# A change to a kernel

A Trainium2 kernel in raw Bass. Each change is traced through the code before it is run; then its result is given, and at the end why.

## The inputs

From the reference program:

~~~python
D_MODEL = 1024
BATCH = 1
SEQ = 512
DEPTH = 2
GRID_W = 64
CTX_LEN = 256
D_MIX = D_MODEL
GROUP_W = D_MIX // 4
HEAD_DIM = 64
NA_HEADS = GROUP_W // HEAD_DIM
NA_WIN_ROWS = 8
NA_WIN_COLS = 16
CONV_CH = GROUP_W
CONV_K = 31
GQA_Q_HEADS = GROUP_W // HEAD_DIM
GQA_KV_HEADS = GQA_Q_HEADS // 2
DIFF_HEADS = 4
DIFF_QK_DIM = GROUP_W // (2 * DIFF_HEADS)
DIFF_V_DIM = 2 * DIFF_QK_DIM
N_EXPERTS = 16
D_EXPERT = D_MODEL
EC_CAPACITY_FACTOR = 2
Q_BLOCK = 128
ROPE_BASE = 10000.0
EPS = 1e-6
IN_SPLITS = (
    NA_HEADS * HEAD_DIM, NA_HEADS * HEAD_DIM, NA_HEADS * HEAD_DIM,
    2 * CONV_CH,
    GQA_Q_HEADS * HEAD_DIM, GQA_KV_HEADS * HEAD_DIM, GQA_KV_HEADS * HEAD_DIM,
    2 * DIFF_HEADS * DIFF_QK_DIM, 2 * DIFF_HEADS * DIFF_QK_DIM, DIFF_HEADS * DIFF_V_DIM,
)
D_IN = sum(IN_SPLITS)
IN_OFFSETS = tuple(int(v) for v in np.cumsum(IN_SPLITS)[:-1])
kernel_name = "hybrid_parallel_group_diffusion_block"
~~~

The reference program's inputs, by name, type and shape:

~~~text
x: float32 [1, 512, 1024]
c: float32 [1, 1024]
ctx: float32 [1, 256, 1024]
c_ctx: float32 [1024]
norm1_g: float32 [2, 1024]
w_mod: float32 [2, 1024, 6144]
b_mod: float32 [2, 6144]
w_in: float32 [2, 1024, 2560]
na_rpb: float32 [2, 4, 15, 31]
conv_dw_w: float32 [2, 31, 256]
conv_dw_b: float32 [2, 256]
conv_ln_g: float32 [2, 256]
conv_ln_b: float32 [2, 256]
conv_pw_w: float32 [2, 256, 256]
conv_pw_b: float32 [2, 256]
gqa_qn_g: float32 [2, 64]
gqa_kn_g: float32 [2, 64]
diff_lq1: float32 [2, 32]
diff_lk1: float32 [2, 32]
diff_lq2: float32 [2, 32]
diff_lk2: float32 [2, 32]
diff_norm_g: float32 [2, 64]
w_out: float32 [2, 1024, 1024]
norm2_g: float32 [2, 1024]
w_router: float32 [2, 1024, 16]
w_gate: float32 [2, 16, 1024, 1024]
w_up: float32 [2, 16, 1024, 1024]
w_down: float32 [2, 16, 1024, 1024]
final_g: float32 [1024]
~~~

## The kernel

This version passes the check below. Parts that the changes do not touch are left out, as marked.

~~~python
from contextlib import ExitStack
import math
import numpy as np
# ... lines 4 to 9 stand in the diff
P = 128
D = 1024
KD = D // P
LAT, CTX = 512, 256
TOK = LAT + CTX
TL, TC = LAT // P, CTX // P
LAYERS = 2
GRID_W, ROWS = 64, LAT // 64
# ... lines 18 to 20 left out
HD = 64
DQ = 32
E = 16
CAP_L, CAP_C = 2 * LAT // E, 2 * CTX // E
# ... lines 25 to 30 left out
PAIRS = E // 2
LAM_INIT = [0.8 - 0.6 * math.exp(-0.3 * l) for l in range(LAYERS)]
NEG = -1.0e30
SMALL = {}
_at = 0
for _name, _n in (("router", KD * E), ("b_mod", 96), ("norm1", 16), ("norm2", 16), ("taps", 2 * TAPS), ("dw_b", 2), ("ln_g", 2),
                  ("ln_b", 2), ("pw_b", 2), ("qn", 1), ("kn", 1), ("dn", 1), ("lam", 4 * DQ),
                  ("final", KD)):
    SMALL[_name] = (_at, _at + _n)
    _at += _n
SMALL_N = _at
# ... lines 42 to 48 stand in the diff
QK_AT = 0
V_AT = QK_AT + 11 * TOK
WORK_AT = V_AT + 6 * 640
ZW = TOK + 4 * HALO
ACCW = ZW - 2 * HALO
# ... lines 54 to 58 left out
TA_AT = TAB_AT + 4 * LAT
TB_AT = TA_AT + TOK
BIAS_DR = 14
BT_AT = WORK_AT
EX_AT = BT_AT + 4 * BIAS_DR * GRID_W
PT_AT = EX_AT + 3 * TOK
# ... lines 65 to 70 stand in the diff
YL_AT = 13056
# ... lines 72 to 88 stand in the diff
    ctx = ExitStack()
    with ctx:
        def sb(name, shape):
            return ctx.enter_context(nc.sbuf_tensor(name, shape, F32))
        ring = sb("ring", [P, RING, KD, BLK])
        h = sb("h", [P, KD, TOK])
        u = sb("u", [P, KD, TOK])
        arena = sb("arena", [P, ARENA])
        small = sb("small", [P, LAYERS, SMALL_N])
        const = sb("const", [P, CONST_N])
        cond = sb("cond", [P, KD, 2])
        cond_t = sb("cond_t", [P, KD, 2])
        cond_w = sb("cond_w", [P, KD, 32])
        mod = sb("mod", [P, LAYERS, 48, 2])
        gain = sb("gain", [P, 2, KD, 2])
        lam = sb("lam", [P, 4])
        qn_s = sb("qn_s", [P, 2])
# ... lines 106 to 115 stand in the diff
            if len(shape) == 2:
                v = v.rearrange("p (a b) -> p a b", b=shape[1])
            if len(shape) == 3:
                v = v.rearrange("p (a b c) -> p a b c", b=shape[1], c=shape[2])
            return v
        def sm(l, name):
            lo, hi = SMALL[name]
            return small[:, l, lo:hi]
        def cst(name, parts=P):
            lo, hi = CONST[name]
            return const[0:parts, lo:hi]
        psf = ps[:, :, :].rearrange("p b n -> p (b n)")
# ... lines 128 to 136 left out
        hn_tmp = [tmp[0], tmp[1], view(ACC_AT, TOK)]
        rope_tmp = [view(ACC_AT + TOK + i * LAT, LAT) for i in range(2)]
        bt = view(BT_AT, 4, BIAS_DR * GRID_W)
        ex = view(EX_AT, 3, TOK)
        pt = view(PT_AT, TOK)
        qst = view(QST_AT, 16, P)
# ... lines 143 to 160 stand in the diff
        used = [ctx.enter_context(nc.semaphore(f"used{s}")) for s in range(RING)]
        names = ("loaded x_loaded stored cond_tanh cond_done mod_mm mod_cp mod_pk mod_ev self0 gain_done lam_dot lam_exp fin_mm fin_sq "
                 "fin_root fin_rinv fin_out").split()
        sig = {n: ctx.enter_context(nc.semaphore(n)) for n in names}
        SINCE = {}
# ... lines 166 to 179 stand in the diff
                "t_dve": (12, 12), "t_act": (12, 0), "o_mm": (12, 12), "o_ev": (12, 12), "y_mm": (2, 2), "y_ev": (2, 2),
                "self": (24, 20)}
        at_sem = {n: ctx.enter_context(nc.semaphore("at_" + n)) for n in ATTN}
        def attn_since(l, kind):
            done = (0, 0) if (l, kind) == (0, "lat") else (TL, 0) if kind == "ctx" else (TL, TC)
            return {n: done[0] * x + done[1] * y for n, (x, y) in ATTN.items()}
        for l in range(LAYERS):
            for n in per_layer:
                sig[n, l] = ctx.enter_context(nc.semaphore(f"{n}_{l}"))
        def parts_of(l, second=False):
            both = [(0, LAT, 0), (LAT, CTX, 1)]
# ... lines 191 to 206 left out
        T_TILES = [("nq", 0, 0, 0), ("nq", 0, 1, 1), ("k", 0, 2, 2), ("k", 0, 3, 3),
# ... lines 208 to 252 left out
        AHEAD = 3
# ... lines 254 to 292 left out
        def _(pe):
# ... lines 294 to 342 left out
            for l in range(LAYERS):
# ... lines 344 to 349 left out
                nt = nv = 0
                pc = parts_of(0)[:2 - l]
                now = None
                for step in P_STEPS:
# ... lines 354 to 361 left out
                    elif what == "t":
                        kind, _, ct, _ = T_TILES[step[1]]
# ... lines 364 to 460 left out
                for kind in kinds(l):
# ... lines 462 to 474 left out
                    def tile(it, first=False, last=False):
# ... lines 476 to 490 left out
                        for i in range(12):
# ... lines 492 to 495 left out
                            src = ex[:, last_score[i] % AHEAD, :]
# ... lines 497 to 541 left out
                if l == 0:
                    pe.wait_ge(sig["mod_ev"], MOD_C + RING * TC)
# ... lines 544 to 548 left out
                pe.wait_ge(sig["c_y", l], since("c_y", l) + 1)
# ... lines 550 to 575 left out
                nt = TL + (TC if l == 0 else 0)
# ... lines 577 to 584 left out
                mm.then_inc(sig["r_grp", l], 1)
                pe.wait_ge(sig["r_cpy", l], since("r_cpy", l) + 1)
# ... lines 587 to 591 left out
                for x in range(2 * nt):
                    if x == UT_FIRST:
                        pe.wait_ge(sig["r_aff", l], since("r_aff", l) + 1)
                        for t in range(nt):
                            mm = pe.transpose(ps[0:E, t // 4, P * (t % 4):P * (t % 4) + P], lg[:, t, :], cst("ident"))
                        mm.then_inc(sig["r_tr", l], 1)
                    if x >= 2:
                        pe.wait_ge(sig["ut_ev", l], since("ut_ev", l) + x - 1)
                    for y in range(4):
# ... lines 601 to 630 stand in the diff
                def block_products(i, bank, cols, stationary, w):
                    for k in range(KD):
                        for c in range(2):
                            if i < 2:
                                mm = pe.matmul(ps[64 * c:64 * c + 64, bank, cols:cols + 256], stationary(k, i),
# ... lines 636 to 639 left out
                                mm = pe.matmul(ps[g:g + 32, bank, cols:cols + 256], stationary(k, 2 + e),
                                               w[e][:, k, 256 * c:256 * c + 256], start=k == 0, stop=k == KD - 1,
                                               tile_position=(0, g))
                        if k == 1:
# ... lines 644 to 660 stand in the diff
                        def transpose_h(i):
                            pe.wait_ge(sig["e_h", l], pp * (2 * NI) + NI * half_p + i + 1)
                            for q in range(4):
                                mm = pe.transpose(ps[:, 2 * i, P * q:P * q + P], h_tok[i][:, P * q:P * q + P], cst("ident"))
                            mm.then_inc(sig["e_ht"], 1)
                        for x in range(4):
                            half, gu = x // 2, x % 2
                            w = []
                            for e in range(2):
# ... lines 670 to 672 left out
                                mm.then_inc(sig["e_gu", l], 1)
# ... lines 674 to 677 left out
                            if both:
                                if x == 0:
                                    pe.wait_ge(sig["e_acc", l], pp * 16 + half_p * 8)
# ... lines 681 to 684 left out
                        for dh in range(2):
                            w = []
                            for i in range(NI):
# ... lines 688 to 692 left out
                                mm.then_inc(sig["e_dn", l], 1)
                                dn += 1
                                count = pp * (2 * DN) + DN * half_p + dn
                                if i == 2:
                                    held = [(n0 + 8 + 2 * dh + e, sig["e_dn", l], count) for e in range(2)]
                                elif not both:
                                    held = [(n, sig["e_dn", l], count)]
                                if dn == 1:
# ... lines 701 to 713 stand in the diff
                                pe.matmul(ps[:, 4 + dt % 2, 0:CTX], yc[:, P * dt:P * dt + P], s_ctx, start=True, stop=True)
                            pe.matmul(ps[:, 6 + dt % 2, :], yl[:, P * dt:P * dt + P], s_lat, start=True,
                                      stop=True).then_inc(sig["e_sc", l], 1)
            for k in range(KD):
                pe.wait_ge(sig["fin_sq"], k + 1)
                pe.matmul(ps[:, 0, :], cst("ones_d"), ex[:, k % 2, 0:LAT], start=k == 0,
                          stop=k == KD - 1).then_inc(sig["fin_mm"], 1)
        @block.scalar
        def _(act):
            act.wait_ge(sig["loaded"], 48)
            act.activation(cond_t[:], cond[:], ACT.Tanh, scale=0.5).then_inc(sig["cond_tanh"], 1)
            def norm(which, l, parts):
                for k in range(KD):
# ... lines 727 to 730 left out
                    elif l:
                        act.wait_ge(sig["e_acc", l - 1], 8 * (PAIRS - 1) + k + 1)
# ... lines 733 to 735 left out
                act.activation(ex[:, 2, 0:t1], bank2(0, t1), ACT.Sqrt, bias=cst("eps")).then_inc(sig[which + "_root", l], 1)
# ... lines 737 to 742 left out
            for l in range(LAYERS):
# ... lines 744 to 749 left out
                nt = nv = 0
                pc = parts_of(0)[:2 - l]
                wc = pc[-1][0] + pc[-1][1]
                for step in P_STEPS:
                    what = step[0]
                    if what == "t":
                        kind, _, _, dst = T_TILES[step[1]]
                        wd = t_width(l, kind)
                        src = bank2(2 * (nt % 2), wd)
                        act.wait_ge(sig["t_mm", l], since("t_mm", l) + nt + 1)
# ... lines 760 to 763 left out
                        else:
                            scale = {"nq": HD ** -0.5, "dq": DQ ** -0.5}.get(kind, 1.0)
# ... lines 766 to 768 left out
                    elif what == "v":
                        _, _, cn, v0 = V_COLS[step[1]]
                        act.wait_ge(sig["v_mm", l], since("v_mm", l) + nv + 1)
                        act.activation(val[:, step[2], v0:v0 + cn], ps[:, 4 + nv % 2, 0:cn],
                                       ACT.Copy).then_inc(sig["v_ev", l], 1)
# ... lines 774 to 781 left out
                    elif what == "c_var":
                        act.wait_ge(sig["c_var", l], since("c_var", l) + 1)
                        act.activation(tmp[2][:, 0:wc], bank2(6, wc), ACT.Sqrt,
                                       bias=cst("eps")).then_inc(sig["c_root", l], 1)
# ... lines 786 to 797 left out
                    elif what == "hn_sq":
                        i = step[1]
                        wd = t_width(l, HN[i][1])
                        act.activation(hn_tmp[i][:, 0:wd], qk[:, HN[i][0], 0:wd], ACT.Square).then_inc(sig["hn_sq", l], 1)
                    elif what == "hn":
                        i = step[1]
                        wd = t_width(l, HN[i][1])
                        act.wait_ge(sig["hn_mm", l], since("hn_mm", l) + i + 1)
                        act.activation(hn_tmp[i][:, 0:wd], bank2(HN_BANK[i], wd), ACT.Sqrt,
                                       bias=cst("eps")).then_inc(sig["hn_root", l], 1)
                act.wait_ge(sig["v_mm", l], since("v_mm", l) + nv)
                act.activation(u[:, 2:4, 0:wc], conv_y[:, :, 0:wc], ACT.Copy).then_inc(sig["c_y", l], 1)
                for kind in kinds(l):
                    s, s0 = at_sem, attn_since(l, kind)
                    lat = kind == "lat"
                    k0, kn, trips = (0, TOK, TL) if lat else (LAT, CTX, TC)
                    def outputs(it):
                        base = it * P + k0
                        act.wait_ge(s["y_mm"], it * 2 + (s0["y_mm"] + 1))
                        act.activation(u[:, 4:8, bass.ds(base, P)], ps[:, 2, :].rearrange("p (a b) -> p a b", b=P),
                                       ACT.Copy).then_inc(s["y_ev"], 1)
                        act.wait_ge(s["y_mm"], it * 2 + (s0["y_mm"] + 2))
                        act.activation(u[:, 0:2, bass.ds(base, P)],
                                       ps[:, 3 if lat else 5, 0:CTX].rearrange("p (a b) -> p a b", b=P),
                                       ACT.Copy).then_inc(s["y_ev"], 1)
                    def tile(it, first=False, last=False):
                        def exp(j, ahead=0):
                            act.wait_ge(s["s_max"], it * 16 + (16 * ahead + s0["s_max"] + nth(j)))
                            src = ex[:, j % AHEAD, 0:kn] if (lat and j >= NA0) else bank2(2 * (j % AHEAD), kn)
                            act.activation(ex[:, j % AHEAD, 0:kn], src, ACT.Exp, bias=negmax[:, j:j + 1],
                                           accum_out=sums[:, j:j + 1]).then_inc(s["s_exp"], 1)
                        if first:
                            for j in EARLY.values():
                                exp(j)
                        else:
                            outputs(it - 1)
                        late = []
                        for i in range(12):
                            if lat:
                                act.wait_ge(s["t_mm"], it * 24 + (s0["t_mm"] + 2 * i + 2))
                                act.activation(pt[:, LAT:TOK], ps[:, 7, 0:CTX], ACT.Copy).then_inc(s["t_act"], 1)
                            for j in late:
                                exp(j)
                            new = new_scores(i)
                            early = 0 if i + 1 in DIFF else 1
                            for j in new[:early]:
                                exp(j)
                            if i in EARLY and not last:
                                exp(EARLY[i], 1)
                            late = new[early:]
                        assert not late
# ... lines 849 to 858 left out
                for i in range(2):
                    act.wait_ge(sig["dn_mm", l], since("dn_mm", l) + i + 1)
                    act.activation(ex[:, i, 0:wc], bank2(2 * i, wc), ACT.Sqrt, bias=cst("eps")).then_inc(sig["dn_root", l], 1)
                act.wait_ge(sig["dn_done", l], since("dn_done", l) + 2)
                norm("n2", l, parts_of(l, True))
                nt = TL + (TC if l == 0 else 0)
                act.wait_ge(sig["r_cp", l], since("r_cp", l) + 1)
                act.activation(lg[:, 0:nt, :], lg[:, 0:nt, :], ACT.Exp).then_inc(sig["r_exp", l], 1)
# ... lines 867 to 883 stand in the diff
                take_gather(0, 0)
                with act.Fori(0, PAIRS // 2) as pp:
                    for half_p in range(2):
                        def tanh(i):
                            if i < 2:
                                act.wait_ge(sig["e_gu", l], pp * 16 + 8 * half_p + 5 + i)
                            else:
                                act.wait_ge(sig["e_cgu"], pp * 8 + 4 * half_p + 3)
                            act.activation(h_tok[i], ps[:, 2 * i, :], ACT.Tanh, scale=0.5).then_inc(sig["e_tanh", l], 1)
                        def h_transposed(i):
                            act.wait_ge(sig["e_ht"], pp * (2 * NI) + (l * 3 * PAIRS + NI * half_p + i + 1))
                            for c in range(2):
                                dst = he[i].rearrange("p (b c q) t -> p b c q t", b=2, c=2)[:, :, c, :, :]
                                src = ps[:, 2 * i, :].rearrange("p (b q c t) -> p b q c t", b=2, q=2, c=2)[:, :, :, c, :]
                                last = act.activation(dst, src, ACT.Copy)
                            last.then_inc(sig["e_hev"], 1)
                        def take_y(dh, i):
                            act.wait_ge(sig["e_dn", l], pp * (2 * DN) + DN * half_p + (DN // 2) * dh + i + 1)
                            act.wait_ge(sig["e_sc", l], pp * 16 + 8 * half_p)
# ... lines 903 to 907 left out
                            last.then_inc(sig["e_y", l], 1)
                        for i in range(NI):
                            if i == 2:
                                h_transposed(0)
                            tanh(i)
                        if not both:
                            h_transposed(0)
# ... lines 915 to 926 stand in the diff
                    act.wait_ge(sig["fin_mm"], k - 1)
                act.activation(ex[:, k % 2, 0:LAT], h[:, k, 0:LAT], ACT.Square).then_inc(sig["fin_sq"], 1)
            act.wait_ge(sig["fin_mm"], KD)
            act.activation(ex[:, 2, 0:LAT], ps[:, 0, :], ACT.Sqrt, bias=cst("eps")).then_inc(sig["fin_root"], 1)
        @block.vector
        def _(dve):
            selfs = {}
            def link(ins, key):
                selfs[key] = selfs.get(key, 0) + 1
                ins.then_inc(sig[key], 1)
                dve.wait_ge(sig[key], selfs[key])
            dve.wait_ge(sig["loaded"], 48)
            for l in range(LAYERS):
                lv = sm(l, "lam").rearrange("p (a b) -> p a b", b=DQ)
                for i in range(2):
                    dve.tensor_tensor_reduce(ex[:, i, 0:DQ], lv[:, 2 * i, :], lv[:, 2 * i + 1, :], 1.0, 0.0, ALU.mult,
                                             ALU.add, lam[:, 2 * l + i:2 * l + i + 1]).then_inc(sig["lam_dot"], 1)
# ... lines 944 to 947 left out
            dve.tensor_copy(cond_w[:, :, :].rearrange("p k (r c) -> p k r c", c=2),
                            cond[:].unsqueeze(2).to_broadcast([P, KD, 16, 2])).then_inc(sig["cond_done"], 1)
# ... lines 950 to 958 left out
            def mod_add(m, bank, l, j):
                dve.wait_ge(sig["mod_pk"], m + 1)
                dve.tensor_tensor(mod[:, l, bass.ds(j * 4, 4), :].rearrange("p (c x) d -> p x c d", x=2),
                                  ps[:, bank, 256:264].rearrange("p (x c d) -> p x c d", x=2, c=2),
                                  bm[:, l, bass.ds(j * 4, 4), :].rearrange("p (c x) d -> p x c d", x=2),
                                  ALU.add).then_inc(sig["mod_ev"], 1)
# ... lines 965 to 968 left out
            def make_gain(l, i):
                g = sm(l, ("norm1", "norm2")[i]).rearrange("p (k c) -> p k c", c=2)
                dve.scalar_tensor_tensor(gain[:, i, :, :], mod[:, l, 24 * i + 8:24 * i + 16, :], 1.0, g, ALU.add,
                                         ALU.mult).then_inc(sig["gain_done"], 1)
# ... lines 973 to 976 left out
            def norm(which, l, parts, inverted=False):
                dve.wait_ge(sig[which + "_root", l], since(which + "_root", l) + 1)
                i = 0 if which == "n1" else 1
                for t0, n, c in parts:
                    if not inverted:
                        invert(l, (t0, n, c))
                    for k in range(KD):
                        dve.scalar_tensor_tensor(u[:, k, t0:t0 + n], h[:, k, t0:t0 + n], gain[:, i, k, c:c + 1],
                                                 ex[:, 2, t0:t0 + n], ALU.mult, ALU.mult).then_inc(sig[which + "_pre", l], 1)
            for l in range(LAYERS):
                me = ("self", l)
# ... lines 988 to 1062 left out
                    dve.tensor_tensor(t, ps[:, 2 * (i % 2), :], tab[:, tb + 1, :], ALU.mult).then_inc(sig["rp_done", l], 1)
                    link(dve.tensor_tensor(qk[:, tile, 0:LAT], qk[:, tile, 0:LAT], tab[:, tb, :], ALU.mult), me)
                    dve.wait_ge(sig["rp_done", l], since("rp_done", l) + i + 1)
                    dve.tensor_tensor(qk[:, tile, 0:LAT], qk[:, tile, 0:LAT], t, ALU.add).then_inc(sig["rp_add", l], 1)
# ... lines 1067 to 1080 left out
                for kind in kinds(l):
# ... lines 1082 to 1085 left out
                    def tile(it, first=False, last=False):
                        cnt = [0]
# ... lines 1088 to 1091 left out
                        def top(j, ahead=0):
# ... lines 1093 to 1096 left out
                            if lat and j >= NA0:
                                off = (6 * GRID_W) - it * (2 * GRID_W)
# ... lines 1099 to 1101 left out
                                src = ex[:, j % AHEAD, 0:kn]
                            else:
                                src = bank2(b, kn)
# ... lines 1105 to 1118 left out
                        for i in range(12):
# ... lines 1120 to 1139 left out
                            dve.tensor_scalar(otok[:, HD * hd:HD * hd + HD], ps[:, 7, o0:o0 + HD], rsum[:, j:j + 1], None,
                                              ALU.mult).then_inc(s["o_ev"], 1)
# ... lines 1142 to 1157 left out
                for i in range(2):
                    dve.wait_ge(sig["dn_root", l], since("dn_root", l) + i + 1)
                    link(dve.reciprocal(ex[:, i, 0:wc], ex[:, i, 0:wc]), me)
                    dve.scalar_tensor_tensor(u[:, 6 + i, 0:wc], u[:, 6 + i, 0:wc], qn_s[:, 1:2], ex[:, i, 0:wc], ALU.mult,
                                             ALU.mult).then_inc(sig["dn_done", l], 1)
# ... lines 1163 to 1176 left out
                nt = TL + (TC if l == 0 else 0)
                dve.wait_ge(sig["r_grp", l], since("r_grp", l) + 1)
                dve.tensor_copy(rt[0:16 * nt, :], ps[0:16 * nt, 2, 0:256]).then_inc(sig["r_cpy", l], 1)
# ... lines 1180 to 1186 left out
                dve.tensor_tensor(lgv, lgv, mx6[:, 0:nt].unsqueeze(2).to_broadcast([P, nt, E]),
                                  ALU.subtract).then_inc(sig["r_cp", l], 1)
                dve.wait_ge(sig["r_exp", l], since("r_exp", l) + 1)
                link(dve.tensor_reduce(mx6[:, 0:nt], lgv, AX.X, ALU.add), me)
                link(dve.reciprocal(mx6[:, 0:nt], mx6[:, 0:nt]), me)
# ... lines 1192 to 1240 stand in the diff
                                                     ALU.mult).then_inc(sig["tap", l], 1)
                            dve.wait_ge(sig["tap", l], pp * (2 * NI) + (2 * TAPS + NI * half_p + i + 1))
                            if i < 2:
                                dve.wait_ge(sig["e_gu", l], pp * 16 + 8 * half_p + 7 + i)
                            else:
                                dve.wait_ge(sig["e_cgu"], pp * 8 + 4 * half_p + 4)
                            dve.tensor_tensor(h_tok[i], h_tok[i], ps[:, 2 * i + 1, :], ALU.mult).then_inc(sig["e_h", l], 1)
                        for dt in range(KD):
                            dve.wait_ge(sig["e_sc", l], pp * 16 + 8 * half_p + dt + 1)
# ... lines 1250 to 1254 left out
                            last.then_inc(sig["e_acc", l], 1)
                dve.wait_ge(sig["e_acc", l], 8 * PAIRS)
# ... lines 1257 to 1259 left out
            for k in range(KD):
                dve.scalar_tensor_tensor(u[:, k, 0:LAT], h[:, k, 0:LAT], sm(0, "final")[:, k:k + 1], ex[:, 2, 0:LAT], ALU.mult,
                                         ALU.mult).then_inc(sig["fin_out"], 1)
        @block.gpsimd
        def _(pool):
            for l in range(LAYERS):
                pool.wait_ge(sig["n1_pre", l], since("n1_pre", l) + 2 * KD)
                pool.memset(z[:, :, :], 0.0).then_inc(sig["z_zero", l], 1)
                pool.dma_start(tab[:, :, :], a["tables"]).then_inc(sig["tables", l], 16)
                pool.dma_start(pw[:], a["pw"][l]).then_inc(sig["layer_in", l], 16)
                pool.wait_ge(sig["c_y", l], since("c_y", l) + 1)
                pool.dma_start(bt[:, :, :], a["rpb"][l]).then_inc(sig["bias_ld", l], 16)
                pool.wait_ge(sig["rp_add", l], since("rp_add", l) + 7)
                pool.memset(qst[:, 0:4, :], 0.0).then_inc(sig["q_zero", l], 1)
                pool.wait_ge(sig["q_zero", l], since("q_zero", l) + 1)
                for kind in kinds(l):
                    s, s0 = at_sem, attn_since(l, kind)
                    k0, trips = (0, TL) if kind == "lat" else (LAT, TC)
                    if kind == "ctx":
                        pool.wait_ge(at_sem["s_mm"], 16 * TL)
                    def stage(g, t0, before):
                        for x, (pn, src, dst, tiles, units) in enumerate(STAGE[g]):
                            pool.tensor_copy(qst[dst:dst + pn, units, :],
                                             qk[src:src + pn, tiles, bass.ds(t0, P)]).then_inc(s["q_st"], 1)
# ... lines 1284 to 1290 left out
                    if kind == "lat":
                        pool.wait_ge(sig["bias_ld", l], since("bias_ld", l) + 16)
                        btv = bt[:, :, :].rearrange("p h (m w) -> p (h m) w", w=GRID_W)
                        pool.tensor_tensor(btv, btv, cst("mask").unsqueeze(1).to_broadcast([P, 4 * BIAS_DR, GRID_W]),
                                           ALU.add).then_inc(sig["bias_done", l], 1)
                    with pool.Fori(1, trips) as it:
                        for g in range(3):
                            pool.wait_ge(s["s_mm"], it * 16 + (s0["s_mm"] - 16 + (NA0 if g < 2 else 16)))
                            stage(g, it * P + k0, it * 10 + s0["q_st"])
# ... lines 1300 to 1322 stand in the diff
        lo, hi = CONST[name]
        c[:, lo:hi] = v
    p = np.arange(P)
    put("ident", np.eye(P))
    put("ones_d", 1.0 / D)
    put("ones_c", 1.0 / 256)
    put("ones_h", (p[:, None] // HD == p[None, :] // HD) / HD)
    put("swap32", p[:, None] == (p[None, :] ^ 32))
    put("swap16", p[:, None] == (p[None, :] ^ 16))
    j = p % GRID_W
# ... lines 1333 to 1341 stand in the diff
    t = np.arange(LAT)
    rows, cols = (t // GRID_W).astype(np.float32), (t % GRID_W).astype(np.float32)
    for i, d in enumerate((HD, DQ)):
        half, nf = d // 2, d // 4
        inv = (1.0 / (np.float32(10000.0) ** (np.arange(nf, dtype=np.float32) / np.float32(nf)))).astype(np.float32)
# ... lines 1347 to 1351 left out
def kernel(x, c, ctx, c_ctx, norm1_g, w_mod, b_mod, w_in, na_rpb, conv_dw_w, conv_dw_b, conv_ln_g, conv_ln_b,
# ... lines 1353 to 1356 left out
    L = LAYERS
# ... lines 1358 to 1366 left out
    cmat, tables = constants()
    small = np.zeros((P, L, SMALL_N), np.float32)
    def put(name, v):
        lo, hi = SMALL[name]
        small[:, :, lo:hi] = np.moveaxis(np.asarray(v).reshape(L, P, -1), 0, 1)
# ... lines 1372 to 1381 left out
    put("qn", np.tile(np.asarray(gqa_qn_g), (1, 2)))
    put("kn", np.tile(np.asarray(gqa_kn_g), (1, 2)))
    put("dn", np.tile(np.asarray(diff_norm_g), (1, 2)))
# ... lines 1385 to 1394 left out
    rpb = np.zeros((L, 4, 15, 2 * GRID_W - 1), np.float32)
    rpb[..., GRID_W - WIN_C:GRID_W - WIN_C + 2 * WIN_C - 1] = np.asarray(na_rpb)
    j, w = np.arange(GRID_W)[:, None], np.arange(GRID_W)[None, :]
    rpb = rpb[..., w - j + GRID_W - 1]
    rpb = np.stack([rpb[:, :, 1 - r:1 - r + BIAS_DR] for r in range(2)], 1)
    rpb = np.ascontiguousarray(rpb.transpose(0, 1, 4, 2, 3, 5)).reshape(L, P, 4, BIAS_DR * GRID_W)
# ... lines 1401 to 1407 stand in the diff
    nc = bacc.Bacc("TRN2", target_bir_lowering=False, num_devices=1)
    args = {n: nc.dram_tensor("in_" + n, v.shape, F32, kind="ExternalInput").ap() for n, v in arrays.items()}
    out = nc.dram_tensor("out_t", (P, KD, LAT), F32, kind="ExternalOutput").ap()
    program(nc, args, out)
# ... lines 1412 to 1414 left out
~~~

## The check

Each version is built for the chip and then run in the instruction-level simulator with its race detector on. The run must end, and the outputs must be finite and agree with the reference within bounds. A version can fail by a data race, a semaphore race, a deadlock, NaN or inf, wrong values, a read of memory that it has not written, or a refusal by the build. The simulator fills memory that was never written with NaN and refuses most reads of bytes that still belong to an earlier tile.

## Change 1, to the kernel above

~~~diff
--- before.py
+++ after.py
@@ -4,6 +4,8 @@
 import concourse.bass as bass
 from concourse import mybir
 F32 = mybir.dt.float32
+I32 = mybir.dt.int32
+U32 = mybir.dt.uint32
 ALU = mybir.AluOpType
 ACT = mybir.ActivationFunctionType
 AX = mybir.AxisListType
@@ -42,7 +44,7 @@
 CONST = {}
 _at = 0
 for _name, _n in (("ident", P), ("ones_d", P), ("ones_c", P), ("ones_h", P), ("swap32", P), ("swap16", P),
-                  ("mask", GRID_W), ("iota", 64), ("j_lat", 1), ("j_ctx", 1), ("eps", 1), ("pick", 4)):
+                  ("mask", GRID_W), ("eps", 1), ("pick", 4)):
     CONST[_name] = (_at, _at + _n)
     _at += _n
 CONST_N = _at
@@ -65,6 +67,8 @@
 QST_AT = PT_AT + TOK
 OT_AT = QST_AT + 16 * P
 UTOK_AT = 0
+XT_AT = 0
+XC_AT = XT_AT + D
 XE_AT = UTOK_AT + 6 * D
 HE_AT = XE_AT + 2 * KD * 192
 HTOK_AT = HE_AT + 3 * KD * 64
@@ -72,17 +76,16 @@
 YC_AT = YL_AT + D
 SL_AT = YC_AT + D
 SC_AT = SL_AT + LAT
-GL_AT = SC_AT + CTX
-GC_AT = GL_AT + TL * P
-PBL_AT = GC_AT + TC * 64
-PBC_AT = PBL_AT + 2 * LAT
-PTOK_AT = PBC_AT + 2 * CTX
-LG_AT = PTOK_AT + 6 * (E + 2)
-AFFT_AT = LG_AT + 6 * E
-WRK_AT = AFFT_AT + TOK
-CUM_AT = WRK_AT + TOK
-POS_AT = CUM_AT + TOK
-ARENA = max(OT_AT + 6 * P, TB_AT + TOK, POS_AT + TOK)
+IOTA_AT = SC_AT + CTX
+LG_AT = IOTA_AT + LAT
+WRK_AT = LG_AT + 6 * E
+VAL_AT = WRK_AT + LAT
+IDX_AT = VAL_AT + 64
+RK_AT = IDX_AT + 64
+SLOT_AT = RK_AT + 4 * P
+RT_AT = SLOT_AT + 64
+TK = 48
+ARENA = max(OT_AT + 6 * P, TB_AT + TOK, RT_AT + 256)
 assert EX_AT <= ACC_AT
 assert HTOK_AT + 3 * 512 <= YL_AT
 def program(nc, a, out):
@@ -106,10 +109,12 @@
         negmax = sb("negmax", [P, 16])
         sums = sb("sums", [P, 16])
         rsum = sb("rsum", [P, 16])
-        top8 = sb("top8", [E, 8])
+        rows_l = ctx.enter_context(nc.sbuf_tensor("rows_l", [P, PAIRS], I32))
+        rows_c = ctx.enter_context(nc.sbuf_tensor("rows_c", [64, PAIRS], I32))
+        ranks = ctx.enter_context(nc.sbuf_tensor("ranks", [TK, 64], U32))
         mx6 = sb("mx6", [P, 12])
         ps = ctx.enter_context(nc.psum_tensor("ps", [P, 8, 512], F32))
-        route = nc.dram_tensor("route", [E, 2, TOK], F32, kind="Internal").ap()
+        u_rows = nc.dram_tensor("u_rows", [TOK, D], F32, kind="Internal").ap()
         def view(at, *shape, parts=P):
             n = int(np.prod(shape))
             v = arena[0:parts, at:at + n]
@@ -143,18 +148,19 @@
         pw = view(PW_AT, 2, 256)
         otok = view(OT_AT, TOK)
         utok = view(UTOK_AT, 6, D)
-        gl, gc = view(GL_AT, TL, P), view(GC_AT, TC, 64)
+        xt, xc = view(XT_AT, D), view(XC_AT, D)
         s_lat, s_ctx = view(SL_AT, LAT), view(SC_AT, CTX)
         yl, yc = view(YL_AT, D), view(YC_AT, D)
-        pbl, pbc = view(PBL_AT, 2, LAT), view(PBC_AT, 2, CTX)
-        ptok = view(PTOK_AT, 6, E + 2)
-        rt = view(CUM_AT, 256)
+        iota = view(IOTA_AT, LAT)
+        rk = view(RK_AT, 4, P, parts=TK)
+        wrk, top = view(WRK_AT, LAT, parts=TK), view(VAL_AT, 64, parts=TK)
+        slot_l, gate_l = view(SLOT_AT, PAIRS), view(SLOT_AT + 8, PAIRS)
+        slot_c, gate_c = view(SLOT_AT + 16, PAIRS // 2), view(SLOT_AT + 24, PAIRS // 2)
+        rt = view(RT_AT, 256)
         MOD_TOK = {"start": [view(EX_AT + i * 256, 256) for i in range(2)], "in": [view(TA_AT, 256), view(TB_AT, 256)],
                    "context": [view(PT_AT + (1 + i) * CTX, CTX) for i in range(2)],
                    "out": [view(PT_AT + i * 256, 256) for i in range(2)]}
         lg = view(LG_AT, 6, E)
-        afft, wrk = view(AFFT_AT, TOK, parts=E), view(WRK_AT, TOK, parts=E)
-        cum, pos = view(CUM_AT, TOK, parts=E), view(POS_AT, TOK, parts=E)
         he = [view(HE_AT + i * KD * 64, KD, 64) for i in range(3)]
         h_tok = [view(HTOK_AT + i * 512, 512) for i in range(3)]
         filled = [ctx.enter_context(nc.semaphore(f"filled{s}")) for s in range(RING)]
@@ -166,14 +172,14 @@
         for names_, n_ in (("n1_sq n1_mm n2_sq n2_mm o_mm o_ev", 8), ("n1_pre n1_u n2_pre n2_u", 16), ("t_mm t_ev", 15),
                            ("v_mm v_ev", 18), ("q_zero z_done c_sq c_lin c_tanh c_pw c_out dn_sq dn_mm dn_root dn_done", 2),
                            ("n1_root n2_root z_zero c_mean c_cent c_var c_root c_act bias_done r_mm r_cp r_exp r_aff r_tr "
-                            "r_afft r_pos r_ptr c_y r_grp r_cpy", 1), ("tables layer_in", 16), ("hn_sq hn_mm hn_root hn_done", 3),
-                           ("rp_mm rp_done rp_add", 7), ("bias_ld", 16), ("r_store", 32), ("ut_mm ut_ev", 12)):
+                            "r_afft r_rank r_ptr r_rows r_slot c_y r_grp r_cpy", 1), ("tables layer_in", 16), ("hn_sq hn_mm hn_root hn_done", 3),
+                           ("rp_mm rp_done rp_add", 7), ("bias_ld", 16), ("iota_ld", 16), ("ut_mm ut_ev", 12)):
             for n in names_.split():
                 SINCE[n] = n_
                 sig[n, 0] = sig[n, 1] = ctx.enter_context(nc.semaphore(n))
         def since(n, l):
             return l * SINCE[n]
-        per_layer = "tap e_clear e_bc e_s e_g e_xmm e_xev e_gu e_tanh e_h e_dn e_y e_sc e_acc self".split()
+        per_layer = "tap e_clear u_st e_s e_g e_xmm e_xev e_gu e_tanh e_h e_dn e_y e_sc e_acc self".split()
         for n in ("e_ht", "e_hev", "e_cgu"):
             sig[n] = ctx.enter_context(nc.semaphore(n))
         ATTN = {"q_st": (10, 10), "s_mm": (16, 16), "s_max": (16, 16), "s_exp": (16, 16), "p_diff": (4, 4), "t_mm": (24, 12),
@@ -601,30 +607,26 @@
                         mm = pe.transpose(ps[:, 4 + x % 2, P * y:P * y + P],
                                           u[:, 4 * (x % 2) + y, P * (x // 2):P * (x // 2) + P], cst("ident"))
                     mm.then_inc(sig["ut_mm", l], 1)
-                pe.wait_ge(sig["r_pos", l], since("r_pos", l) + 1)
-                for t in range(nt):
-                    mm = pe.transpose(ps[:, 3, E * t:E * t + E], pos[:, P * t:P * t + P], cst("ident", E)[:, 0:E])
-                mm.then_inc(sig["r_ptr", l], 1)
                 both = l == 0
                 XW = 192 if both else P
+                tk = TK if both else E
+                pe.wait_ge(sig["r_rank", l], since("r_rank", l) + 1)
+                for x in range(4 if both else 2):
+                    mm = pe.transpose(ps[:, 3, tk * x:tk * x + tk], rk[0:tk, x, :], cst("ident", tk)[:, 0:tk])
+                mm.then_inc(sig["r_ptr", l], 1)
                 pe.wait_ge(sig["ut_ev", l], since("ut_ev", l) + 2 * nt)
                 pe.wait_ge(sig["mod_ev"], 2 * MOD_BLOCKS)
                 xe = [view(XE_AT + i * KD * 192, KD, XW) for i in range(2)]
-                def gather(buf, cnt, dts=range(KD)):
-                    pe.wait_ge(sig["e_g", l], cnt + 1)
-                    for dt in dts:
-                        pe.wait_ge(sig["e_xev", l], cnt * 8 + max(dt - 1, 0))
-                        b = 6 + dt % 2
-                        if both:
-                            lo = ps[:, b, 0:XW].rearrange("p (x y) -> p x y", y=64)[:, 0:3:2, :]
-                        else:
-                            lo = ps[:, b, 0:XW]
-                        for t in range(TL):
-                            mm = pe.matmul(lo, utok[:, t, P * dt:P * dt + P], gl[:, t, :], start=t == 0, stop=t == TL - 1)
-                        if both:
-                            for t in range(TC):
-                                mm = pe.matmul(ps[:, b, 64:128], utok[:, TL + t, P * dt:P * dt + P], gc[:, t, :],
-                                               start=t == 0, stop=t == TC - 1)
+                def gather(buf, cnt, groups=range(4)):
+                    pe.wait_ge(sig["e_g", l], (cnt + 1) * (32 if both else 16))
+                    for g in groups:
+                        pe.wait_ge(sig["e_xev", l], cnt * 4 + max(g - 1, 0))
+                        for y in range(2):
+                            d0 = P * (2 * g + y)
+                            mm = pe.transpose(ps[:, 6 + g % 2, XW * y:XW * y + P], xt[:, d0:d0 + P], cst("ident"))
+                            if both:
+                                mm = pe.transpose(ps[:, 6 + g % 2, XW * y + P:XW * y + 192], xc[0:64, d0:d0 + P],
+                                                  cst("ident", 64)[:, 0:64])
                         mm.then_inc(sig["e_xmm", l], 1)
                 NI = 3 if both else 2
                 DN = 3 * 2 if both else 2 * 2
@@ -644,17 +646,17 @@
                             while held:
                                 release(held.pop(0))
                     return mm
-                pe.wait_ge(sig["e_clear", l], 1)
                 gather(0, 0)
+                pe.wait_ge(sig["r_slot", l], since("r_slot", l) + 1)
                 with pe.Fori(0, PAIRS // 2) as pp:
                     for half_p in range(2):
                         buf = half_p
-                        pe.wait_ge(sig["e_xev", l], pp * 16 + (half_p + 1) * 8)
+                        pe.wait_ge(sig["e_xev", l], pp * 8 + (half_p + 1) * 4)
                         n0 = at["exp", l] + 12 * half_p
                         held = []
                         ht0 = pp * (2 * NI) + (l * 3 * PAIRS + NI * half_p)
                         def tokens(k, i):
-                            x0 = (0, 128, 64, 96)[i] if both else 64 * i
+                            x0 = (0, 64, 128, 160)[i]
                             return xe[buf][:, k, x0:x0 + (64 if i < 2 else 32)]
                         def hidden(k, i):
                             return he[i][:, k, :] if i < 2 else he[2][:, k, 32 * (i - 2):32 * (i - 2) + 32]
@@ -701,13 +703,13 @@
                                     for ii in range(1, NI):
                                         transpose_h(ii)
                                     pe.wait_ge(sig["e_acc", l], (pp * 2 + half_p) * 8)
-                                    gather(1 - buf, pp * 2 + half_p + 1, range(4))
-                        gather(1 - buf, pp * 2 + half_p + 1, range(4, KD))
+                                    gather(1 - buf, pp * 2 + half_p + 1, range(2))
+                        gather(1 - buf, pp * 2 + half_p + 1, range(2, 4))
                         while held:
                             release(held.pop(0))
                         pe.wait_ge(sig["e_s", l], pp * 2 + half_p + 1)
                         pe.wait_ge(sig["e_y", l], pp * (2 * DN) + DN * half_p + DN)
-                        pe.wait_ge(sig["e_xev", l], (pp * 2 + half_p + 2) * 8)
+                        pe.wait_ge(sig["e_xev", l], (pp * 2 + half_p + 2) * 4)
                         for dt in range(KD):
                             pe.wait_ge(sig["e_acc", l], pp * 16 + half_p * 8 + max(dt - 1, 0))
                             if both and half_p:
@@ -867,17 +869,25 @@
                 for x in range(2 * nt):
                     if x == UT_FIRST:
                         act.wait_ge(sig["r_tr", l], since("r_tr", l) + 1)
-                        act.activation(afft[:, 0:P * nt], psf[0:E, 0:P * nt], ACT.Copy, scale=0.5).then_inc(sig["r_afft", l], 1)
+                        if l == 0:
+                            act.wait_ge(sig["e_clear", l], 1)
+                            act.activation(wrk[32:48, 0:CTX], psf[0:E, LAT:TOK], ACT.Copy, scale=0.5)
+                        act.activation(wrk[0:E, :], psf[0:E, 0:LAT], ACT.Copy, scale=0.5).then_inc(sig["r_afft", l], 1)
                     act.wait_ge(sig["ut_mm", l], since("ut_mm", l) + x + 1)
                     act.activation(utok[:, x // 2, 512 * (x % 2):512 * (x % 2) + 512], ps[:, 4 + x % 2, :],
                                    ACT.Copy).then_inc(sig["ut_ev", l], 1)
+                    if x % 2:
+                        act.wait_ge(sig["ut_ev", l], since("ut_ev", l) + x + 1)
+                        act.dma_start(u_rows[P * (x // 2):P * (x // 2) + P, :], utok[:, x // 2, :]).then_inc(sig["u_st", l], 16)
                 both = l == 0
                 XW = 192 if both else P
                 xe = [view(XE_AT + i * KD * 192, KD, XW) for i in range(2)]
-                def take_gather(buf, cnt, dts=range(KD)):
-                    for dt in dts:
-                        act.wait_ge(sig["e_xmm", l], cnt * 8 + dt + 1)
-                        act.activation(xe[buf][:, dt, :], ps[:, 6 + dt % 2, 0:XW], ACT.Copy).then_inc(sig["e_xev", l], 1)
+                def take_gather(buf, cnt, groups=range(4)):
+                    for g in groups:
+                        act.wait_ge(sig["e_xmm", l], cnt * 4 + g + 1)
+                        act.activation(xe[buf][:, 2 * g:2 * g + 2, :],
+                                       ps[:, 6 + g % 2, 0:2 * XW].rearrange("p (a b) -> p a b", b=XW),
+                                       ACT.Copy).then_inc(sig["e_xev", l], 1)
                 NI = 3 if both else 2
                 DN = 3 * 2 if both else 2 * 2
                 act.wait_ge(sig["ut_ev", l], since("ut_ev", l) + 2 * nt)
@@ -915,12 +925,12 @@
                         take_y(0, 0)
                         for i in range(1, NI):
                             h_transposed(i)
-                        take_gather(1 - half_p, pp * 2 + half_p + 1, range(4))
+                        take_gather(1 - half_p, pp * 2 + half_p + 1, range(2))
                         for i in range(1, NI):
                             take_y(0, i)
                         for i in range(NI):
                             take_y(1, i)
-                        take_gather(1 - half_p, pp * 2 + half_p + 1, range(4, KD))
+                        take_gather(1 - half_p, pp * 2 + half_p + 1, range(2, 4))
             for k in range(KD):
                 act.wait_ge(sig["e_acc", LAYERS - 1], 8 * (PAIRS - 1) + k + 1)
                 if k >= 2:
@@ -1192,49 +1202,55 @@
                 dve.tensor_tensor(lgv, lgv, mx6[:, 0:nt].unsqueeze(2).to_broadcast([P, nt, E]),
                                   ALU.mult).then_inc(sig["r_aff", l], 1)
                 dve.wait_ge(sig["r_afft", l], since("r_afft", l) + 1)
-                wt = P * nt
-                link(dve.tensor_copy(wrk[:, 0:wt], afft[:, 0:wt]), me)
-                groups = [(0, LAT, CAP_L)] + ([(LAT, CTX, CAP_C)] if l == 0 else [])
-                for t0, n, cap in groups:
-                    for r in range(cap // 8):
-                        link(dve.max(top8[:], wrk[:, t0:t0 + n]), me)
-                        link(dve.match_replace(wrk[:, t0:t0 + n], top8[:], wrk[:, t0:t0 + n], -1.0), me)
-                link(dve.tensor_scalar(wrk[:, 0:wt], wrk[:, 0:wt], 0.0, None, ALU.is_lt), me)
-                for t0, n, cap in groups:
-                    link(dve.tensor_tensor_scan(cum[:, t0:t0 + n], wrk[:, t0:t0 + n], wrk[:, t0:t0 + n], 0.0, ALU.add,
-                                                ALU.max), me)
-                link(dve.tensor_tensor(pos[:, 0:wt], cum[:, 0:wt], wrk[:, 0:wt], ALU.mult), me)
-                dve.tensor_scalar(pos[:, 0:wt], pos[:, 0:wt], -1.0, None, ALU.add).then_inc(sig["r_pos", l], 1)
+                both = l == 0
+                tk = TK if both else E
+                for r in range(8):
+                    best, at8 = top[0:tk, 8 * r:8 * r + 8], ranks[0:tk, 8 * r:8 * r + 8]
+                    link(dve.max(best, wrk[0:tk, :]), me)
+                    last = dve.max_index(at8, best, wrk[0:tk, :])
+                    if r < 7:
+                        link(last, me)
+                        link(dve.match_replace(wrk[0:tk, :], best, wrk[0:tk, :], -1.0), me)
+                link(last, me)
+                for x, (src, n) in enumerate(((ranks, 64), (top, 64), (ranks, 32), (top, 32))[:4 if both else 2]):
+                    last = dve.tensor_copy(rk[0:tk, x, :].rearrange("p (c j) -> p c j", j=n),
+                                           src[0:tk, 0:n].unsqueeze(1).to_broadcast([tk, P // n, n]))
+                last.then_inc(sig["r_rank", l], 1)
+                dve.wait_ge(sig["r_ptr", l], since("r_ptr", l) + 1)
+                for e in range(2):
+                    part = slice(64 * e, 64 * e + 64)
+                    last = dve.tensor_copy(rows_l[part, :], ps[part, 3, e:E:2])
+                if both:
+                    for e in range(2):
+                        part = slice(32 * e, 32 * e + 32)
+                        last = dve.tensor_scalar(rows_c[part, :], ps[part, 3, 2 * tk + 32 + e:2 * tk + 48:2], float(LAT), None,
+                                                 ALU.add)
+                last.then_inc(sig["r_rows", l], 1)
+                for e in range(2):
+                    part = slice(64 * e, 64 * e + 64)
+                    dve.tensor_copy(slot_l[part, :], ps[part, 3, e:E:2])
+                    last = dve.tensor_copy(gate_l[part, :], ps[part, 3, tk + e:tk + E:2])
+                if both:
+                    for e in range(4):
+                        part = slice(32 * e, 32 * e + 32)
+                        dve.tensor_copy(slot_c[part, :], ps[part, 3, 2 * tk + 32 + e:2 * tk + 48:4])
+                        last = dve.tensor_copy(gate_c[part, :], ps[part, 3, 3 * tk + 32 + e:3 * tk + 48:4])
+                last.then_inc(sig["r_slot", l], 1)
+                dve.wait_ge(sig["r_slot", l], since("r_slot", l) + 1)
+                dve.wait_ge(sig["iota_ld", l], since("iota_ld", l) + 16)
                 if l == 0:
                     dve.wait_ge(sig["mod_ev"], 2 * MOD_BLOCKS)
-                both = l == 0
-                dve.wait_ge(sig["e_clear", l], 1)
-                dve.wait_ge(sig["r_ptr", l], since("r_ptr", l) + 1)
-                link(dve.tensor_copy(ptok[:, 0:nt, 0:E], ps[:, 3, 0:E * nt].rearrange("p (t e) -> p t e", e=E)), me)
-                def one_hot(cnt, off):
-                    dve.wait_ge(sig["e_xmm", l], cnt * 8)
-                    last = dve.tensor_tensor(gl[:, :, :].rearrange("p t (e j) -> p t e j", j=64),
-                                             cst("iota").unsqueeze(1).unsqueeze(1).to_broadcast([P, TL, 2, 64]),
-                                             ptok[:, 0:TL, bass.ds(off, 2)].unsqueeze(3).to_broadcast([P, TL, 2, 64]),
-                                             ALU.is_equal)
-                    if both:
-                        last = dve.tensor_tensor(gc[:, :, :].rearrange("p t (e j) -> p t e j", j=32),
-                                                 cst("iota")[:, 0:32].unsqueeze(1).unsqueeze(1).to_broadcast([P, TC, 2, 32]),
-                                                 ptok[:, TL:TL + TC, bass.ds(off, 2)].unsqueeze(3).to_broadcast([P, TC, 2, 32]),
-                                                 ALU.is_equal)
-                    last.then_inc(sig["e_g", l], 1)
-                one_hot(0, 0)
                 NI = 3 if both else 2
                 with dve.Fori(0, PAIRS // 2) as pp:
                     for half_p in range(2):
-                        dve.wait_ge(sig["e_bc", l], (pp * 2 + half_p + 1) * 16 * (4 if both else 2))
                         dve.wait_ge(sig["e_sc", l], (pp * 2 + half_p) * 8)
-                        last = dve.scalar_tensor_tensor(s_lat, pbl[:, 0, :], cst("j_lat"), pbl[:, 1, :], ALU.is_equal, ALU.mult)
+                        pair = bass.ds(pp * 2 + half_p, 1)
+                        last = dve.tensor_scalar(s_lat, iota, slot_l[:, pair], gate_l[:, pair], ALU.is_equal, ALU.mult)
                         if both and half_p:
-                            last = dve.scalar_tensor_tensor(s_ctx, pbc[:, 0, :], cst("j_ctx"), pbc[:, 1, :], ALU.is_equal,
-                                                            ALU.mult)
+                            pair = bass.ds(pp, 1)
+                            last = dve.tensor_scalar(s_ctx, iota[:, 0:CTX], slot_c[:, pair], gate_c[:, pair], ALU.is_equal,
+                                                     ALU.mult)
                         last.then_inc(sig["e_s", l], 1)
-                        one_hot(pp * 2 + half_p + 1, pp * 4 + (2 * half_p + 2))
                         for i in range(NI):
                             dve.wait_ge(sig["e_tanh", l], pp * (2 * NI) + NI * half_p + i + 1)
                             dve.scalar_tensor_tensor(h_tok[i], h_tok[i], 1.0, ps[:, 2 * i, :], ALU.add,
@@ -1300,23 +1316,19 @@
                 nt = TL + (TC if l == 0 else 0)
                 pool.wait_ge(sig["n2_pre", l], since("n2_pre", l) + KD * len(parts_of(l, True)))
                 both = l == 0
-                pool.memset(ptok[:, :, :], -1.0).then_inc(sig["e_clear", l], 1)
-                pool.wait_ge(sig["r_pos", l], since("r_pos", l) + 1)
-                pool.dma_start(route[:, 0, 0:P * nt], pos[:, 0:P * nt]).then_inc(sig["r_store", l], 16)
-                pool.dma_start(route[:, 1, 0:P * nt], afft[:, 0:P * nt]).then_inc(sig["r_store", l], 16)
-                pool.wait_ge(sig["r_store", l], since("r_store", l) + 32)
-                pool.wait_ge(sig["e_clear", l], 1)
-                with pool.Fori(0, PAIRS // 2) as pp:
-                    for half_p in range(2):
-                        pool.wait_ge(sig["e_s", l], pp * 2 + half_p)
-                        for e in range(2):
-                            expert = bass.ds(pp * 4 + (2 * half_p + e), 1)
-                            src = route[expert, :, 0:LAT].to_broadcast([64, 2, LAT])
-                            pool.dma_start(pbl[64 * e:64 * e + 64, :, :], src).then_inc(sig["e_bc", l], 16)
-                            if both:
-                                r0 = 64 * half_p + 32 * e
-                                src = route[expert, :, LAT:TOK].to_broadcast([32, 2, CTX])
-                                pool.dma_start(pbc[r0:r0 + 32, :, :], src).then_inc(sig["e_bc", l], 16)
+                if both:
+                    pool.memset(wrk, -1.0).then_inc(sig["e_clear", l], 1)
+                pool.dma_start(iota, a["iota"]).then_inc(sig["iota_ld", l], 16)
+                pool.wait_ge(sig["u_st", l], 16 * nt)
+                pool.wait_ge(sig["r_rows", l], since("r_rows", l) + 1)
+                for p in range(PAIRS):
+                    if p:
+                        pool.wait_ge(sig["e_xmm", l], 4 * p)
+                    pool.indirect_dma_start(xt, None, u_rows[:, :], bass.IndirectOffsetOnAxis(rows_l[:, p:p + 1], 0)
+                                            ).then_inc(sig["e_g", l], 16)
+                    if both:
+                        pool.indirect_dma_start(xc[0:64, :], None, u_rows[:, :], bass.IndirectOffsetOnAxis(rows_c[:, p:p + 1], 0)
+                                                ).then_inc(sig["e_g", l], 16)
 def constants():
     c = np.zeros((P, CONST_N), np.float32)
     def put(name, v):
@@ -1333,9 +1345,6 @@
     start = np.clip(j - WIN_C // 2, 0, GRID_W - WIN_C)[:, None]
     w = np.arange(GRID_W)[None, :]
     put("mask", np.where((w >= start) & (w < start + WIN_C), 0.0, NEG))
-    put("iota", np.arange(64)[None, :])
-    put("j_lat", (p % 64)[:, None])
-    put("j_ctx", (p % 32)[:, None])
     put("eps", EPS)
     put("pick", (p[:, None] // 64 == np.arange(4)[None, :] // 2) & (p[:, None] % 32 == np.arange(4)[None, :] % 2))
     tables = np.zeros((P, 4, LAT), np.float32)
@@ -1401,7 +1410,7 @@
     arrays = {
         "x": np.ascontiguousarray(np.moveaxis(stream.T.reshape(KD, P, TOK), 0, 1)),
         "cond": np.ascontiguousarray(np.stack([cols(np.asarray(c)[0]), cols(c_ctx)], -1)),
-        "const": cmat, "tables": tables, "small": small, "rpb": rpb,
+        "const": cmat, "tables": tables, "iota": np.tile(np.arange(LAT, dtype=np.float32), (P, 1)), "small": small, "rpb": rpb,
         "w_mod": blocks(w_mod), "w_in": blocks(w_in), "w_out": blocks(w_out), "w_exp": w_exp,
         "pw": np.ascontiguousarray(np.moveaxis(np.asarray(conv_pw_w).reshape(L, 2, P, 256), 1, 2)),
     }
~~~

### Trace

1. Hunks in order.
- I32 and U32 names are added. CONST loses `iota`, `j_lat`, `j_ctx`.
- Arena map: `XT_AT`, `XC_AT` sit over utok, and iota, lg, wrk, top, rk, slot/gate and rt follow `SC_AT`.
- New SBUF `rows_l`, `rows_c`, `ranks`; DRAM `route` becomes `u_rows`.
- Semaphores: r_pos, r_store, e_bc go; r_rank, r_rows, r_slot, iota_ld, u_st arrive.
- PE: rank transposes into bank 3; `gather` becomes transposes of xt/xc into banks 6 and 7, four groups; e_g now counts DMA; e_xev and e_xmm go from 8 to 4 per gather.
- ACT: affinities copied to wrk, utok stored to `u_rows`, `take_gather` by groups.
- DVE: top-64 with indices, rows/slots/gates from bank 3, one_hot removed, s_lat/s_ctx by tensor_scalar.
- Pool: memset of wrk, iota load, 8 passes of indirect gathers per layer. Host: iota array.

2. Arena overlaps. `WORK_AT` = 8448 + 3840 = 12288, so `EX_AT` = 12288 + 3584 = 15872 and `PT_AT` = 18176. `IOTA_AT` = 15104 + 512 + 256 = 15872, LG 16384, WRK 16480, VAL 16992, RK 17120, SLOT 17632, RT 17696, ending at 17952. Does the iota load or the wrk memset hit ex while the norm uses it? Pool first runs `pool.wait_ge(sig["n2_pre", l], ... KD * len(parts_of(l, True)))`, which follows every read of ex by the second norm. The "out" mod tiles begin at 18176, beyond the end. Closed. `OT_AT + 6 * P` = 21760 still sets the arena size, so space does not grow there.

3. wrk contents. In layer 0 rows 0:16 get the latent part and rows 32:48 columns 0:256 the context part. Who writes rows 16:32 and the remaining columns? `pool.memset(wrk, -1.0)` with e_clear, and ACT waits e_clear before its writes. DVE waits r_afft, incremented by the later ACT copy. Source `psf[0:E, LAT:TOK]` is bank 1, where t = 4, 5 were transposed. ACT starts at partition 32, a quadrant start. Layer 1 uses tk = 16, all written. Closed.

4. Top-64. Round r: max, link, max_index, link, match_replace with link. For r = 7 there is no replace, then `link(last, me)`. `top` and `ranks` have 64 columns, 8 rounds. Context uses only the first 32. rk block x=0 repeats 64 ranks twice, x=2 repeats 32 ranks four times, so partition q holds rank q mod 64 or q mod 32.

5. Bank 3 columns. PE writes tk*x to tk*x+tk: 0..47, 48..95, 96..143, 144..191. DVE reads `e:E:2` for latent ranks, `tk + e:tk + E:2` for gates, and `2 * tk + 32 + e:2 * tk + 48:2` for context ranks, 8 columns each. With step 4 there are 4 columns, matching `PAIRS // 2`. Partition parts 64e and 32e match the expert halves. The rank + 512 addresses a context row of `u_rows`. The loop's use of bank 3 follows `pe.wait_ge(sig["r_slot", l], ...)`. Closed.

6. Does xt overwrite utok while a store still reads it? xt is utok[:, 0, :] and xc lies over utok[:, 1, :]. Pool waits `u_st` >= 16 * nt (96 in layer 0), which is all six stores at their full count, the condition the Trainium skill's DMA page gives for landed data. Each store follows ACT's own wait `ut_ev` >= x + 1. After that the DRAM rows are whole and utok has no other reader, since PE now reads xt. Closed.

7. Gather layout. Layer 0: XW = 192, transposes fill XW*y .. +128 and +128 .. +192, 384 columns of one bank. ACT copies `0:2 * XW` into xe[2g:2g+2]. `tokens` uses (0, 64, 128, 160), matching latent pair then context pair. Layer 1: XW = 128, starts 0 and 64. e_xev limits: `cnt * 4 + max(g - 1, 0)`, so group 2 waits for group 0's copy in the same bank. Group 0 of the next gather waits for all four previous. Closed.

8. Reuse of xt. Pool for p >= 1 waits `e_xmm` >= 4p, and group 3 of gather p-1 raises e_xmm to 4p. That increment rides on the last transpose, and the Trainium skill says MATMULs complete in program order, so earlier reads are finished. Two gathers share e_g, but PE waits for the sum of both (32 more), and the next pair is not issued until PE has finished. No ambiguous wait.

9. How many gathers does PE ask for? `gather(0, 0)` is cnt 0. The loop is `pe.Fori(0, PAIRS // 2)` with two halves; PAIRS = 8, so pp = 0..3.
- pp 0, half 0: cnt = 1; half 1: cnt = 2.
- pp 1, half 1: cnt = 4.
- pp 3, half 0: cnt = 7; half 1: cnt = 3*2 + 1 + 1 = 8.
That is nine gathers, cnt 0..8. Each begins with `pe.wait_ge(sig["e_g", l], (cnt + 1) * (32 if both else 16))`, and cnt = 8 in layer 0 needs 288.

10. How many does Pool supply? `for p in range(PAIRS)` runs p = 0..7 with two increments of 16: 8 * 32 = 256. The removed DVE code had `one_hot(0, 0)` plus `one_hot(pp * 2 + half_p + 1, ...)` in the loop, which was nine increments, with ptok padded to `E + 2` columns for the ninth. Does anything else raise e_g? It is a per-layer semaphore; both one_hot calls are gone and the new DVE loop has none. The Pool loop is printed whole and is followed by `def constants()`. So e_g stops at 256 and 288 is never reached.

11. Does a condition skip the ninth gather? `gather(1 - buf, pp * 2 + half_p + 1, range(2))` stands under a Python test on dn and the body is emitted for each half; pp is a runtime register, so this Python test exempts no trip. The second call, `range(2, 4)`, stands plainly in the half body and has the same wait. Even if the first were skipped, this one blocks. In layer 1 the numbers would be 144 wanted against 128 supplied.

12. Who waits on PE then? ACT's `take_gather(1 - half_p, 8, range(2))` needs e_xmm >= 33, while it stands at 32. DVE needs e_sc of the last pair, which PE issues later. Layer 1's Pool waits on its norm. Nothing frees PE.

13. Remaining places. `iota_ld` is waited by DVE before the first s_lat, and s_lat and s_ctx rewrites wait `e_sc`. slot and gate are waited through r_slot on the engine that wrote them. The tensor_scalar pointer scalars are [P, 1] fp32. The indirect gathers are issued from Pool, where the Trainium skill places indirect DMA. No earlier fault appears.

14. Weighing: steps 2 to 8 and 13 close. Steps 9 to 11 give a wait of 288 against a total of 256, on every schedule, at the last pair of layer 0. The forecast is that the kernel builds, runs the first seven pairs and part of the eighth, then stops with PE waiting for ever.

Verdict before the run: it deadlocks (chance of passing: 3 in 100).

### Result

The version deadlocked.

~~~text
DeadlockException: Deadlock detected!
simulate(): machine quiescent with 9 timeline(s) still parked — deadlock:
  The program has branches, so an instruction said to be still to come may never run.
  Core 0: PE is stuck at I-3705 (EventSemaphore, just before kernel.py:626): e_g_0 (Sem206) is 256 and must be >= 288. Everything found on this core that adds to it has run; PL I-10339 (DMACopy, kernel.py:1330) is the last in program order.
  Core 0: PL is stuck at I-10341 (Memset, kernel.py:1283): n1_pre (Sem132) is 16 and must be >= 32. DVE I-9050 (TensorScalarPtr, kernel.py:994) would add 1, but comes 27 instructions after I-9007, where DVE is stuck; 15 more instructions would add to it.
  Core 0: ACT is stuck at I-6842 (Activation, kernel.py:888): e_xmm_0 (Sem207) is 32 and must be >= 33. PE I-3172 (Matmult, kernel.py:628) adds 1 on each pass of its loop, and PE is stuck in that loop at I-3705; 7 more instructions would add to it.
  Core 0: DVE is stuck at I-9007 (TensorScalarPtr, kernel.py:1266): e_sc_0 (Sem214) is 56 and must be >= 57. PE I-3335 (Matmult, kernel.py:717) adds 1 on each pass of its loop, and PE is stuck in that loop at I-3705; 15 more instructions would add to it.
  Core 0: SP is stuck at I-204 (DMACopy, kernel.py:278): used3 (Sem107) is 30 and must be >= 31. PE I-2901 (EventSemaphore, jus
~~~

## Trying a fix

Steps 9 to 11 found this fault. The message's `e_g_0` at 256 is the eight passes of `for p in range(PAIRS)`, 32 each; the 288 PE needs is `(cnt + 1) * 32` at cnt 8. The parked ACT, DVE and PL waits follow from it; the SP line is cut.

~~~diff
--- before.py
+++ after.py
@@ -1322,11 +1322,12 @@
                 pool.wait_ge(sig["u_st", l], 16 * nt)
                 pool.wait_ge(sig["r_rows", l], since("r_rows", l) + 1)
-                for p in range(PAIRS):
+                for p in range(PAIRS + 1):
+                    q = min(p, PAIRS - 1)
                     if p:
                         pool.wait_ge(sig["e_xmm", l], 4 * p)
-                    pool.indirect_dma_start(xt, None, u_rows[:, :], bass.IndirectOffsetOnAxis(rows_l[:, p:p + 1], 0)
+                    pool.indirect_dma_start(xt, None, u_rows[:, :], bass.IndirectOffsetOnAxis(rows_l[:, q:q + 1], 0)
                                             ).then_inc(sig["e_g", l], 16)
                     if both:
-                        pool.indirect_dma_start(xc[0:64, :], None, u_rows[:, :], bass.IndirectOffsetOnAxis(rows_c[:, p:p + 1], 0)
+                        pool.indirect_dma_start(xc[0:64, :], None, u_rows[:, :], bass.IndirectOffsetOnAxis(rows_c[:, q:q + 1], 0)
                                                 ).then_inc(sig["e_g", l], 16)
 def constants():
~~~

Nine passes raise `e_g` to 288 in layer 0 and 144 in layer 1, the exact last waits of PE. The ninth waits for `e_xmm` at 32, then repeats the last pair's valid rows; its copy in `xe` is never used by a product. No space is added. PE consumes the ninth before the last `e_sc`, so layer 1's reuse of the arena and `u_rows` stays ordered. The main risk is a fault in layer 1 or wrong values, which the deadlock hid. Chance of passing: 86 in 100.

The patched version passed the check.

The run confirms that nine passes end the deadlock and that the outputs then agree with the reference within bounds; the patched version was not run on a chip. The patch cures the fault: it supplies the missing increments and loosens no wait. It keeps the change whole, at the cost of one more gather in each layer, two indirect DMAs in layer 0 and one in layer 1, whose data no product uses.

## Why change 1 failed

The rule that decides the case is the code's own count: a wait for at least a count needs increments that add up to at least that count, look-ahead included. Before the change, DVE's `one_hot(0, 0)` plus one `one_hot` in each half gave nine increments, with `ptok` padded to `E + 2` columns for the ninth. A chip would hang too, since no instruction can supply the missing 32.

The trace in hindsight. Steps 9 and 10 decided it, and both hold. One claim in step 2 is unsupported: "`OT_AT + 6 * P` = 21760 still sets the arena size" needs `TB_AT + TOK`, which rests on the left-out `TAB_AT`; the printed lines show only that 21760 exceeds 17952. Step 11's layer 1 figures, 144 against 128, are sound arithmetic, but the failing version stopped before them. The patched version, which changes only the Pool loop, bears out in the simulator the places the trace closed, such as `xt` over `utok` and the rank columns; it settles nothing about the chip.

To carry over. When a prefetch's producer is rewritten or moves to another engine, count the consumer's requests including the look-ahead past the last trip, and check that the new producer's increments sum to at least the final wait value.
